# Start of the kernel: packing and turning of the per-feature constants, the first RMSNorm scale kept in PSUM, early order of work on all engines

A Trainium2 kernel in raw Bass, reviewed for correctness before it was run.

## The reference

~~~python
import jax, jax.numpy as jnp
from jax import lax
import numpy as np
D_MODEL = 1024
BATCH = 1
SEQ = 512
DEPTH = 1
DEC_BATCH = 8
DEC_SEQ = 1
PAST_LEN = 4096
PAGE_SIZE = 128
D_A = D_MODEL
D_B = D_MODEL
GROUP = 128
CONV_A_W = 31
CONV_B_W = 3
CONV_F_W = 3
D_FF = 2816
D_IN = 2 * D_A + 3 * D_B + 2 * D_MODEL
RMS_EPS = 1e-6
LN_EPS = 1e-5
kernel_name = "hybrid_conformer_shortconv_convffn_step"
def _rmsnorm(x, g):
    xf = x.astype(jnp.float32)
    r = lax.rsqrt(jnp.mean(xf * xf, axis=-1, keepdims=True) + RMS_EPS)
    return (xf * r).astype(x.dtype) * g
def _layernorm(x, g, b):
    xf = x.astype(jnp.float32)
    mu = jnp.mean(xf, axis=-1, keepdims=True)
    var = jnp.mean(jnp.square(xf - mu), axis=-1, keepdims=True)
    return ((xf - mu) * lax.rsqrt(var + LN_EPS)).astype(x.dtype) * g + b
def _causal_dwconv(u, buf, w):
    width = w.shape[0]
    full = jnp.concatenate([buf.astype(u.dtype), u], axis=1)
    out = lax.conv_general_dilated(
        full, w[:, None, :].astype(u.dtype), window_strides=(1,), padding="VALID",
        dimension_numbers=("NWC", "WIO", "NWC"), feature_group_count=u.shape[-1])
    new_buf = full[:, full.shape[1] - (width - 1):]
    return out, new_buf
def _layer(x, buf_a, buf_b, buf_f, g_mix, w_in, conv_a_w, conv_a_b, ln_a_g, ln_a_b, w_a_out,
           conv_b_w, w_b_out, w_o, g_ffn, w_up, conv_f_w, w_down):
    h = _rmsnorm(x, g_mix)
    z = jnp.einsum("btd,de->bte", h, w_in)
    splits = np.cumsum([D_A, D_A, D_B, D_B, D_B, D_MODEL]).tolist()
    a_val, a_gate, b_B, b_C, b_x, g_A, g_B = jnp.split(z, splits, axis=-1)
    u = a_val * jax.nn.sigmoid(a_gate)
    v, new_a = _causal_dwconv(u, buf_a, conv_a_w)
    v = _layernorm(v + conv_a_b, ln_a_g, ln_a_b)
    y_a = jnp.einsum("btc,cd->btd", jax.nn.silu(v), w_a_out)
    q, new_b = _causal_dwconv(b_C * b_x, buf_b, conv_b_w)
    y_b = jnp.einsum("btc,cd->btd", b_B * q, w_b_out)
    merged = jax.nn.sigmoid(g_A) * y_a + jax.nn.sigmoid(g_B) * y_b
    x = x + jnp.einsum("btd,de->bte", merged, w_o)
    h2 = _rmsnorm(x, g_ffn)
    f = jnp.einsum("btd,df->btf", h2, w_up)
    f_gate, f_up = jnp.split(f, [D_FF], axis=-1)
    f_conv, new_f = _causal_dwconv(f_gate, buf_f, conv_f_w)
    x = x + jnp.einsum("btf,fd->btd", jax.nn.silu(f_conv) * f_up, w_down)
    return x, new_a, new_b, new_f
def _trunk(x, bufs_a, bufs_b, bufs_f, g_mix, w_in, conv_a_w, conv_a_b, ln_a_g, ln_a_b, w_a_out,
           conv_b_w, w_b_out, w_o, g_ffn, w_up, conv_f_w, w_down, g_final):
    new_a, new_b, new_f = [], [], []
    for l in range(DEPTH):
        x, na, nb, nf = _layer(x, bufs_a[l], bufs_b[l], bufs_f[l], g_mix[l], w_in[l], conv_a_w[l],
                               conv_a_b[l], ln_a_g[l], ln_a_b[l], w_a_out[l], conv_b_w[l], w_b_out[l],
                               w_o[l], g_ffn[l], w_up[l], conv_f_w[l], w_down[l])
        new_a.append(na); new_b.append(nb); new_f.append(nf)
    y = _rmsnorm(x, g_final)
    return y, jnp.stack(new_a), jnp.stack(new_b), jnp.stack(new_f)
def setup_inputs(seed: int = 0) -> dict:
    key = jax.random.key(seed)
    ks = jax.random.split(key, 24)
    f32 = jnp.float32
    nrm = lambda k, shape, s: (jax.random.normal(k, shape, f32) * s)
    return {
        "x_prompt": nrm(ks[0], (BATCH, SEQ, D_MODEL), 1.0),
        "x_sample": nrm(ks[1], (DEC_BATCH, DEC_SEQ, D_MODEL), 1.0),
        "state_conv_a": nrm(ks[2], (DEPTH, DEC_BATCH, CONV_A_W - 1, D_A), 0.5),
        "state_conv_b": nrm(ks[3], (DEPTH, DEC_BATCH, CONV_B_W - 1, D_B), 0.5),
        "state_conv_ffn": nrm(ks[4], (DEPTH, DEC_BATCH, CONV_F_W - 1, D_FF), 1.0),
        "g_mix": 1.0 + nrm(ks[5], (DEPTH, D_MODEL), 0.02),
        "w_in": nrm(ks[6], (DEPTH, D_MODEL, D_IN), D_MODEL ** -0.5),
        "conv_a_w": nrm(ks[7], (DEPTH, CONV_A_W, D_A), CONV_A_W ** -0.5),
        "conv_a_b": nrm(ks[8], (DEPTH, D_A), 0.02),
        "ln_a_g": 1.0 + nrm(ks[9], (DEPTH, D_A), 0.02),
        "ln_a_b": nrm(ks[10], (DEPTH, D_A), 0.02),
        "w_a_out": nrm(ks[11], (DEPTH, D_A, D_MODEL), D_A ** -0.5),
        "conv_b_w": nrm(ks[12], (DEPTH, CONV_B_W, D_B), CONV_B_W ** -0.5),
        "w_b_out": nrm(ks[13], (DEPTH, D_B, D_MODEL), D_B ** -0.5),
        "w_o": nrm(ks[14], (DEPTH, D_MODEL, D_MODEL), D_MODEL ** -0.5),
        "g_ffn": 1.0 + nrm(ks[15], (DEPTH, D_MODEL), 0.02),
        "w_up": nrm(ks[16], (DEPTH, D_MODEL, 2 * D_FF), D_MODEL ** -0.5),
        "conv_f_w": nrm(ks[17], (DEPTH, CONV_F_W, D_FF), CONV_F_W ** -0.5),
        "w_down": nrm(ks[18], (DEPTH, D_FF, D_MODEL), D_FF ** -0.5),
        "g_final": 1.0 + nrm(ks[19], (D_MODEL,), 0.02),
    }
def reference(x_prompt, x_sample, state_conv_a, state_conv_b, state_conv_ffn, g_mix, w_in, conv_a_w,
              conv_a_b, ln_a_g, ln_a_b, w_a_out, conv_b_w, w_b_out, w_o, g_ffn, w_up, conv_f_w,
              w_down, g_final):
    dt = x_prompt.dtype
    zeros_a = jnp.zeros((DEPTH, BATCH, CONV_A_W - 1, D_A), dt)
    zeros_b = jnp.zeros((DEPTH, BATCH, CONV_B_W - 1, D_B), dt)
    zeros_f = jnp.zeros((DEPTH, BATCH, CONV_F_W - 1, D_FF), dt)
    y_prompt, pa, pb, pf = _trunk(x_prompt, zeros_a, zeros_b, zeros_f, g_mix, w_in, conv_a_w, conv_a_b,
                                  ln_a_g, ln_a_b, w_a_out, conv_b_w, w_b_out, w_o, g_ffn, w_up,
                                  conv_f_w, w_down, g_final)
    y_sample, sa, sb, sf = _trunk(x_sample, state_conv_a, state_conv_b, state_conv_ffn, g_mix, w_in,
                                  conv_a_w, conv_a_b, ln_a_g, ln_a_b, w_a_out, conv_b_w, w_b_out, w_o,
                                  g_ffn, w_up, conv_f_w, w_down, g_final)
    return (y_prompt, y_sample, pa, pb, pf, sa, sb, sf)
_drawn_inputs = setup_inputs
def setup_inputs(seed=0):
    import zlib
    import numpy as np
    out = dict(_drawn_inputs(seed))
    spreads = {}
    factors = {'conv_a_b': 4.754, 'ln_a_g': 7.707, 'ln_a_b': 8.0, 'g_ffn': 2.911, 'g_final': 2.836}
    for name, (base, spread) in spreads.items():
        noise = np.random.default_rng([zlib.crc32(name.encode()), seed]).standard_normal(out[name].shape)
        drawn = base * np.exp(spread * noise) if base else spread * noise
        out[name] = __import__('jax').numpy.asarray(drawn.astype(out[name].dtype))
    for name, factor in factors.items():
        out[name] = (out[name] * factor).astype(out[name].dtype)
    return out
~~~

## The kernel before

This version passed the check below.

Parts that the change does not touch are left out, as marked.

~~~python
from contextlib import ExitStack
import concourse.bass as bass
from concourse import mybir
P = 128
ALU = mybir.AluOpType
ACT = mybir.ActivationFunctionType
F32 = mybir.dt.float32
F32R = mybir.dt.float32r
X = mybir.AxisListType.X
RMS_EPS = 1e-6
LN_EPS = 1e-5
RING = 4
POOL_TAPS = 10
DVE_TAPS = (15, 2, 4)
START = 1
def build(nc, x_prompt, x_sample, state_a, state_b, state_f, g_mix, w_in, conv_a_w, conv_a_b, ln_a_g, ln_a_b,
          w_a_out, conv_b_w, w_b_out, w_o, g_ffn, w_up, conv_f_w, w_down, g_final,
          y_prompt, y_sample, a_prompt, b_prompt, f_prompt, a_sample, b_sample, f_sample):
    _, SEQ, D = x_prompt.shape
    B = x_sample.shape[0]
    WA, WB = conv_a_w.shape[1], conv_b_w.shape[1]
    FF = w_down.shape[1]
    KT = D // P
    FT = FF // P
    N = SEQ + B
    H = N // 2
    PADA, PADB = WA - 1, WB - 1
    TT = SEQ // P
    POOL_N, DVE_N = POOL_TAPS, sum(DVE_TAPS)
    TAP_CUTS = [sum(DVE_TAPS[:j]) for j in range(len(DVE_TAPS) + 1)]
    MIX_N = DVE_TAPS[0]
    assert POOL_N + DVE_N == WA
    assert KT == 8 and FT == 22 and WB == 3 and N % 4 == 0 and H <= 512
    C_WA, C_BA, C_LG, C_LB, C_GM, C_GF, C_WB = 0, WA, WA + 1, WA + 2, WA + 3, WA + 4, WA + 5
    C_SB = C_WB + WB
    NC = C_SB + B * PADB
    CF_W = B * PADB
    NCF = CF_W + WB
    G_MIX, G_B, G_BOUT, G_GATE, G_AOUT, G_O, G_UP = 0, 32, 40, 48, 64, 72, 80
    G_DOWN = G_UP + 2 * FT
    KSPLIT = (6, 6, 5, 5)
    KFIRST = (0, 6, 12, 17)
    S_Q, S_V, S_M, S_H, S_G = 0, 8, 16, 24, 32
    SQUARE_STEPS = {2 + j: (2 * j, 2 * j + 1) for j in range(KT // 2)}
    ROOT_STEP = KT - 1
    with ExitStack() as ctx:
        def sb(name, shape, dt=F32, stack=ctx):
            return stack.enter_context(nc.sbuf_tensor(name, shape, dt))
        def sem(name):
            return ctx.enter_context(nc.semaphore(name))
        ident = sb("ident", [P, P])
        cst = sb("cst", [P, KT, NC])
        tmp = sb("tmp", [P, 3, N])
        cx = sb("cx", [P, PADB + N])
        stat = sb("stat", [P, 24])
        raw = sb("raw", [P, RING, KT, P])
        w_hi = sb("w_hi", [P, RING, KT, P], F32R)
        w_lo = sb("w_lo", [P, RING, KT, P], F32R)
        xT = sb("xT", [P, KT, N])
        early = ExitStack()
        sb("act_tiles_0_to_7", [P, 2 * KT * N], F32R, early)
# ... lines 62 to 64 left out
        UW = PADA + N
# ... lines 66 to 68 left out
        FREE = KT * (3 * N + UW) - 2 * (FT - KT) * N
# ... lines 70 to 83 left out
        assert (TT + 3) * D + (PADA + PADB + 2 * B) * KT + 4 * P <= 2 * KT * N and (TT + 3) * D >= (2 * KT - 3) * N
        psum = ctx.enter_context(nc.psum_tensor("psum", [P, 8, 512], F32))
        uf = u[:, :, :].rearrange("p t n -> p (t n)")
        tf = tmp[:, :, :].rearrange("p t n -> p (t n)")
        vf = v[:, :, :].rearrange("p t n -> p (t n)")
        gaf = gate_a[:, :, :].rearrange("p t n -> p (t n)")
        ybf = y_b[:, :, :].rearrange("p t n -> p (t n)")
        x_tok = [vf[:, t * D:(t + 1) * D] for t in range(TT)] + [ybf[0:B, D:2 * D]]
        TOK = [(TT, B)] + [(t, P) for t in range(TT)]
        crow = ybf[0:NC, 0:D]
        rms_inv = gate_a[:, 0, :]
        unit_row = gaf[:, N:N + P]
        diag = [gaf[:, N + (t + 1) * P:N + (t + 2) * P] for t in range(TT + 1)]
        u0 = KT * UW - FREE
        frow = uf[0:NCF, 0:FF]
        rinv = uf[:, u0:u0 + N]
        up_n = uf[:, u0 + N:u0 + 2 * N]
        cst_f = uf[:, u0 + 2 * N:u0 + 2 * N + FT * NCF].rearrange("p (t c) -> p t c", c=NCF)
        s2_at = u0 + 2 * N + FT * NCF
        ssum = uf[:, s2_at:s2_at + N]
# ... lines 104 to 111 left out
        SH = B * PADA // 2
        assert SH == PADA * KT // 2
        st_row = [ap.rearrange("p (h c) -> p h c", h=2) for ap in
                  (t1[0:SH, B * WA:B * WA + 2 * P], cx[0:SH, PADB:PADB + 2 * P])]
        f_stage = [t2[:, j * P:(j + 1) * P] for j in range(3)]
        vsum = cx[:, 0:N]
        ms, rs = stat[:, 0:5], stat[:, 5:10]
        win_sum = stat[:, 10:18]
        x_in = [sem(f"x_in{t}") for t in range(TT + 1)]
        rows_in, frows_in, gf_in, state_in = sem("rows_in"), sem("frows_in"), sem("gf_in"), [sem("state_in0"), sem("state_in1")]
        raw_in = [sem(f"raw_in{s}") for s in range(RING)]
        const_set, stat_set, ident_set = sem("const_set"), sem("stat_set"), sem("ident_set")
        cst_turned, cst_done = sem("cst_turned"), sem("cst_done")
        unit_set, x_squared, x_mean, x_root, x_inv, diag_done, rms_spread, rms_copied = (
            sem(n) for n in ("unit_set", "x_squared", "x_mean", "x_root", "x_inv", "diag_done", "rms_spread", "rms_copied"))
        x_turned, xT_done, hg_done, h_hi, h_lo_even, h_lo_odd = (
            sem(n) for n in ("x_turned", "xT_done", "hg_done", "h_hi", "h_lo_even", "h_lo_odd"))
        xT_half = sem("xT_half")
        hi_done, lo_done, mm_done, evicted = sem("hi_done"), sem("lo_done"), sem("mm_done"), sem("evicted")
        act_hi, act_lo, prod_done = sem("act_hi"), sem("act_lo"), sem("prod_done")
        u_done, prod_in, pool_sum, conv_b, tail_b_done = (sem(n) for n in ("u_done", "prod_in", "pool_sum", "conv_b", "tail_b_done"))
        tap_merged = sem("tap_merged")
        dve_tap = [sem(f"dve_tap{group}") for group in range(len(DVE_TAPS))]
        a_packed, a_turned, a_staged, state_turned, win_done, win_conv, v_done = (
# ... lines 136 to 153 left out
        def summed(i, k):
            return (POOL_N - 1) * i + k + POOL_N
        def halves(ap):
            return ap.rearrange("p (a b) -> p a b", a=2)
        def tile(t, i, lo=0, hi=None):
            hi = t.shape[2] if hi is None else hi
            return t[:, bass.ds(i, 1), lo:hi].rearrange("p o n -> p (o n)")
        def scal(t, i, c):
            return t[:, bass.ds(i, 1), c:c + 1].rearrange("p o c -> p (o c)")
        def acc(s):
            return psum[:, 2 * (s % 2):2 * (s % 2) + 2, 0:H]
        stat_banks = psum[:, 6:8, 0:H]
        N0 = 2 * P
        LAST = [(0, N0), (N0, N)]
        def last_acc(part):
            lo, hi = LAST[part]
            return psum[:, 2 + part, 0:hi - lo]
        def last_tile(t):
            return psum[0:P if t < TT else B, (6, 7, 4, 5, 7)[t], 0:P]
        def kview(w, rows=None):
            w = w[0] if rows is None else w[0, rows[0]:rows[1], :]
            return w.rearrange("(k p) n -> p k n", p=P)
        wi = kview(w_in)
        COL = {"a_val": 0, "a_gate": D, "b_B": 2 * D, "b_C": 3 * D, "b_x": 4 * D, "g_A": 5 * D, "g_B": 6 * D}
        block = ctx.enter_context(nc.Block())
        @block.sync
        def _(sp):
            sp.dma_start(x_tok[TT], x_sample.rearrange("b s d -> (b s) d")).then_inc(x_in[TT], 16)
            for t in range(TT):
                if t == TT - 1:
                    for r, n, src in ((C_WA, WA, conv_a_w[0]), (C_BA, 1, conv_a_b), (C_LG, 1, ln_a_g), (C_LB, 1, ln_a_b),
                                      (C_GM, 1, g_mix), (C_GF, 1, g_ffn), (C_WB, WB, conv_b_w[0]),
                                      (C_SB, B * PADB, state_b[0].rearrange("b k c -> (b k) c"))):
                        sp.dma_start(crow[r:r + n, :], src).then_inc(rows_in, 16)
                sp.dma_start(x_tok[t], x_prompt[0, t * P:(t + 1) * P, :]).then_inc(x_in[t], 16)
            def load(g, s, src, k=KT):
                sp.wait_ge(lo_done, g - (RING - 1))
                sp.dma_start(raw[:, s, 0:k, :], src).then_inc(raw_in[s], 16)
            def pairs(first, names, w, it):
                for s in range(4):
                    c = names[s % 2] + (s // 2) * P + 2 * P * it
                    load(first + s, s, w[:, :, bass.ds(c, P)])
            for s in range(RING):
                c = (COL["a_val"], COL["a_gate"])[s % 2] + (s // 2) * P
                sp.dma_start(raw[:, s, :, :], wi[:, :, c:c + P]).then_inc(raw_in[s], 16)
            pairs(G_MIX + 4, (COL["b_C"], COL["b_x"]), wi, 0)
            with sp.Fori(1, KT // 2) as it:
                pairs(G_MIX + 8 * it, (COL["a_val"], COL["a_gate"]), wi, it)
                pairs(G_MIX + 8 * it + 4, (COL["b_C"], COL["b_x"]), wi, it)
            def plain(first, w, col):
                with sp.Fori(0, KT // RING) as it:
                    for s in range(RING):
                        load(first + RING * it + s, s, w[:, :, bass.ds(col + s * P + RING * P * it, P)])
            for old, new in ((state_a, a_sample), (state_b, b_sample), (state_f, f_sample)):
                k = old.shape[2]
                sp.dma_start(new[0, :, 0:k - 1, :], old[0, :, 1:k, :]).then_inc(old_out, 16)
            plain(G_B, wi, COL["b_B"])
            plain(G_BOUT, kview(w_b_out), 0)
# ... lines 212 to 223 left out
            for t in range(TT):
                sp.wait_ge(y_done, t + 1)
                sp.dma_start(y_prompt[0, t * P:(t + 1) * P, :], y[:, t, :]).then_inc(y_out, 16)
            sp.wait_ge(y_out, 16 * (TT + 1))
            sp.wait_ge(old_out, 16 * 3)
            sp.wait_ge(state_out, 16 * 8)
        @block.gpsimd
        def _(pool):
            pool.sem_inc(pool_sum, summed(0, 0))
            pool.memset(ident[:, :], 0.0).then_inc(ident_set, 1)
            pool.wait_ge(ident_set, 1)
            pool.affine_select(out=ident[:, :], in_=ident[:, :], compare_op=ALU.not_equal, fill=1.0, base=0,
                               pattern=[[-1, P]], channel_multiplier=1).then_inc(ident_set, 1)
            pool.memset(u[:, :, 0:PADA], 0.0).then_inc(const_set, 1)
            pool.memset(cx[:, 0:PADB], 0.0).then_inc(const_set, 1)
            pool.wait_ge(const_set, 2)
            for k in range(1, KT, 2):
                pool.wait_ge(h_hi, k + 1)
                pool.tensor_tensor(act[:, 2 * k + 1, :], h_tmp[k % 4], act[:, 2 * k, :], ALU.subtract).then_inc(h_lo_odd, 1)
            for i in range(KT):
                part = gate_a[:, i, 0:SEQ]
# ... lines 245 to 249 left out
        def _(sc):
            for started in (tail_b_done, win_done, fg_tail, silu_done, y_squared):
                sc.sem_inc(started, START)
            def hi_split(g, s, k=KT, first=False):
                if first:
                    sc.wait_ge(raw_in[s], 16)
                else:
                    sc.wait_ge(raw_in[s], (g - s) * (16 // RING) + 16)
                    sc.wait_ge(mm_done, g - (RING - 1))
                sc.activation(w_hi[:, s, 0:k, :], raw[:, s, 0:k, :], ACT.Copy).then_inc(hi_done, 1)
            def evict(g, s, out, func):
                sc.wait_ge(mm_done, g + 1)
                sc.wait_ge(evicted, out_of(g - 1))
                sc.activation(halves(out), acc(s), func).then_inc(evicted, 1)
            def act_hi_split(out, src, sem_, value, scale=None):
                sc.wait_ge(sem_, value)
                if scale is None:
                    sc.activation(out, src, ACT.Copy).then_inc(act_hi, 1)
                else:
                    sc.activation(out, src, ACT.Copy, scale=scale).then_inc(act_hi, 1)
            sc.wait_ge(stat_set, 1)
            sc.activation(rs, ms, ACT.Sqrt).then_inc(table_set, 1)
            for j, (t, n) in enumerate(TOK):
                sc.wait_ge(x_in[t], 16)
                if j > 0:
                    sc.wait_ge(x_squared, j)
                sc.activation(tf[0:n, 0:D], x_tok[t], ACT.Square, accum_out=stat[0:n, 18 + t:19 + t]).then_inc(x_squared, 1)
                sc.wait_ge(x_mean, j + 1)
                sc.activation(rs[0:n, t:t + 1], ms[0:n, t:t + 1], ACT.Sqrt).then_inc(x_root, 1)
            sc.wait_ge(cst_turned, 1)
            sc.activation(cst[:, :, :], psum[:, 6, 0:KT * NC].rearrange("p (t c) -> p t c", c=NC), ACT.Copy).then_inc(cst_done, 1)
            sc.activation(rms_inv[:, SEQ:N], psum[:, 6, KT * NC:KT * NC + B], ACT.Copy).then_inc(rms_copied, 1)
            sc.wait_ge(x_turned, TT + 1)
            sc.activation(xT[:, 0:KT // 2, SEQ - P:SEQ], psum[:, 2 * (TT % 3), :].rearrange("p (k n) -> p k n", k=4),
                          ACT.Copy).then_inc(xT_half, 1)
            sc.wait_ge(rms_spread, TT + 1)
            sc.activation(rms_inv[:, 0:SEQ], psum[:, 7, 0:SEQ], ACT.Copy).then_inc(rms_copied, 1)
            hi_split(0, 0, first=True)
            for k in range(KT):
                if k == 2:
                    hi_split(1, 1, first=True)
                sc.wait_ge(hg_done, k + 1)
                sc.activation(act[:, 2 * k, :], h_tmp[k % 4], ACT.Copy).then_inc(h_hi, 1)
            for s in range(2, RING):
                hi_split(s, s, first=True)
            sc.activation(rs, ms, ACT.Sigmoid).then_inc(table_set, 1)
            def products(i, first, last):
                for k in range(first, last):
                    if k == 0:
                        sc.wait_ge(u_done, START + i + 1)
                        out = tile(gate_a, i, 0, SEQ)
                    else:
                        sc.wait_ge(pool_sum, summed(i - 1, k))
                        out = prods[:, k - 1, :]
                    sc.activation(out, tile(u, i, k, k + SEQ), ACT.Copy, scale=scal(cst, i, C_WA + k)).then_inc(prod_in, 1)
            prod_cuts = {2: ((0, 0, 4),), 3: ((0, 4, 8),), 4: ((0, 8, POOL_N), (1, 0, 1)), 5: ((1, 1, 4),), 6: ((1, 4, 8),),
                         7: ((1, 8, POOL_N),)}
            with sc.Fori(0, KT // 2) as it:
                for s in range(8):
# ... lines 309 to 319 left out
                    if s in (5, 7):
                        sc.wait_ge(evicted, out_of(g))
                        sc.activation(tail_b[:, :, bass.ds(i, 1)].rearrange("p r o -> p (r o)"), cx[:, SEQ:SEQ + PADB + B],
                                      ACT.Copy).then_inc(tail_b_done, 1)
            def load_state(i):
                src = state_a[0].rearrange("b k c -> (b k) c")[:, i * P:(i + 1) * P]
# ... lines 326 to 328 left out
            for c, n, first in ((0, PADA, SEQ), (PADA * KT, B, PADA + SEQ)):
                sc.activation(a_pack[:, c:c + n * KT].rearrange("p (r t) -> p t r", t=KT), u[:, :, first:first + n],
                              ACT.Copy).then_inc(a_packed, 1)
            def state_tile(i):
                sc.wait_ge(state_turned, i + 1)
# ... lines 334 to 337 left out
                sc.activation(win[:, :, 0:PADA], psum[:, 4, 0:B * PADA].rearrange("p (b k) -> p b k", k=PADA),
                              ACT.Copy).then_inc(win_done, 1)
                sc.activation(win[:, :, PADA:WA].rearrange("p b k -> p (b k)"), tile(u, i, PADA + SEQ, UW),
                              ACT.Copy).then_inc(win_done, 1)
            def b_step(i, s):
                state_tile(i)
# ... lines 344 to 352 left out
            for j, n in enumerate((SH, SH, B * KT, nb + B * KT)):
                sc.activation(stage[0:n, j, :], psum[0:n, 5, j * P:(j + 1) * P], ACT.Copy).then_inc(a_staged, 1)
            rows = lambda ap: ap.rearrange("r (t c) -> (r t) c", c=P)
            last_rows = lambda ap, k: ap[0, :, k - 1, :].rearrange("b (t c) -> b t c", c=P)
# ... lines 357 to 432 left out
            with sc.Fori(0, FT // 2) as it:
                for s in range(RING):
# ... lines 435 to 437 left out
                    if s % 2 == 0:
                        sc.wait_ge(evicted, out_of(g))
                        sc.activation(tail_f[:, :, bass.ds(i, 1)].rearrange("p r o -> p (r o)"),
                                      cx[:, SEQ:SEQ + PADB + B], ACT.Copy).then_inc(fg_tail, 1)
                        sc.wait_ge(conv_f, START + 6 * i + 6)
                        sc.wait_ge(prod_done, START + 2 * KT + i)
# ... lines 444 to 450 left out
            for j in range(3):
                sc.wait_ge(f_turned, j + 1)
                n = nf if j == 0 else hb * FT
                sc.activation(f_stage[j][0:n, :], psum[0:n, 4 + j, 0:P], ACT.Copy).then_inc(f_staged, 1)
                sc.wait_ge(f_staged, j + 1)
                if j == 0:
# ... lines 457 to 495 left out
            sc.wait_ge(y_scaled, START + 2 * (KT - 1) + TT + 1)
            sc.activation(y[0:B, TT, :], y[0:B, TT, :], ACT.Copy, scale=rs[0:B, TT:TT + 1]).then_inc(y_done_sc, 1)
            sc.wait_ge(y_done_sc, 1)
            sc.dma_start(y_sample.rearrange("b s d -> (b s) d"), y[0:B, TT, :]).then_inc(y_out, 16)
        @block.vector
        def _(ve):
# ... lines 502 to 514 left out
            def out_of_psum(g, t):
                ve.wait_ge(mm_done, g + 1)
                ve.wait_ge(evicted, out_of(t - 1))
            def copy_xT(j):
                t, n = TOK[j]
                ve.wait_ge(x_turned, j + 1)
                pair = 2 * (j % 3)
                ve.tensor_scalar(xT[:, :, t * P:t * P + n].rearrange("p (b k) n -> p b k n", b=2),
                                 psum[:, pair:pair + 2, :].rearrange("p b (k n) -> p b k n", k=4)[:, :, :, 0:n],
                                 1.0, None, ALU.mult).then_inc(xT_done, 1)
            ve.memset(unit_row, 1.0).then_inc(unit_set, 1)
            ve.wait_ge(ident_set, 2)
            for j, (t, n) in enumerate(TOK):
                ve.wait_ge(x_squared, j + 1)
                ve.tensor_scalar(ms[0:n, t:t + 1], stat[0:n, 18 + t:19 + t], 1.0 / D, RMS_EPS, ALU.mult, ALU.add).then_inc(x_mean, 1)
                if 0 < j < TT:
                    copy_xT(j - 1)
                ve.wait_ge(x_root, j + 1)
                ve.reciprocal(rs[0:n, t:t + 1], rs[0:n, t:t + 1]).then_inc(x_inv, 1)
                ve.wait_ge(x_inv, j + 1)
                ve.tensor_scalar(diag[t][0:n, 0:n], ident[0:n, 0:n], rs[0:n, t:t + 1], None, ALU.mult).then_inc(diag_done, 1)
            copy_xT(TT - 1)
            ve.wait_ge(x_turned, TT + 1)
            ve.tensor_scalar(xT[:, KT // 2:KT, SEQ - P:SEQ], psum[:, 2 * (TT % 3) + 1, :].rearrange("p (k n) -> p k n", k=4),
                             1.0, None, ALU.mult).then_inc(xT_done, 1)
            ve.wait_ge(xT_done, TT + 1)
            ve.wait_ge(xT_half, 1)
            ve.wait_ge(cst_done, 1)
            ve.wait_ge(rms_copied, 2)
            ve.wait_ge(const_set, 2)
            for k in range(KT):
                if k >= 4:
                    ve.wait_ge((h_lo_even, h_lo_odd)[k % 2], k // 2 - 1)
                ve.scalar_tensor_tensor(out=h_tmp[k % 4], in0=xT[:, k, :], scalar=cst[:, k, C_GM:C_GM + 1], in1=rms_inv,
                                        op0=ALU.mult, op1=ALU.mult).then_inc(hg_done, 1)
                if k % 2 == 1:
                    ve.wait_ge(h_hi, k)
                    ve.tensor_tensor(act[:, 2 * k - 1, :], h_tmp[(k - 1) % 4], act[:, 2 * k - 2, :],
                                     ALU.subtract).then_inc(h_lo_even, 1)
            for s in range(RING):
                lo_split(s, s, first=True)
            def mix_taps(i, par, first, last):
                for k in range(first, last):
                    src, w = tile(u, i, POOL_N + k, POOL_N + k + SEQ), scal(cst, i, C_WA + POOL_N + k)
                    out = psum[:, 4 + 2 * par + k % 2, 0:SEQ]
                    if k == 0:
                        ve.wait_ge(u_done, START + i + 1)
                        ve.wait_ge(tap_merged, merged(i - 2))
                        ve.tensor_scalar(out, src, w, scal(cst, i, C_BA), ALU.mult, ALU.add).then_inc(dve_tap[0], 1)
                    elif k == 1:
                        ve.tensor_scalar(out, src, w, None, ALU.mult).then_inc(dve_tap[0], 1)
                    else:
                        ve.wait_ge(dve_tap[0], MIX_N * i + k - 1)
                        ve.scalar_tensor_tensor(out=tile(v, i, 0, SEQ) if k == MIX_N - 2 else out, in0=src, scalar=w,
                                                in1=out, op0=ALU.mult, op1=ALU.add).then_inc(dve_tap[0], 1)
                if last == MIX_N:
                    ve.wait_ge(dve_tap[0], MIX_N * i + MIX_N)
                    ve.tensor_tensor(tile(v, i, 0, SEQ), psum[:, 4 + 2 * par + (MIX_N - 1) % 2, 0:SEQ], tile(v, i, 0, SEQ),
                                     ALU.add).then_inc(tap_merged, 1)
            def taps(i, group, first, last):
                for j in range(first, last):
                    k = TAP_CUTS[group] + j
# ... lines 577 to 587 left out
            def narrow(i, out_main, out_side, w, w_c, state, s_c, done):
                for k in range(WB):
# ... lines 590 to 592 left out
                    for j, (out, src) in enumerate(((out_main, cx[:, k:k + SEQ]), (out_side, side))):
                        if k == 0:
                            ve.tensor_scalar(out, src, wk, None, ALU.mult).then_inc(done, 1)
                        else:
                            ve.wait_ge(done, START + 6 * i + 2 * k + j - 1)
# ... lines 598 to 601 left out
            def mix_steps(it, first=False):
                for s in range(8):
                    g = G_MIX + 8 * it + s
                    i = 2 * it + (s % 4) // 2
                    if s in (1, 3):
                        ve.wait_ge(evicted, out_of(g))
                        ve.tensor_tensor(tile(u, i, PADA, UW), t0, t1, ALU.mult).then_inc(u_done, 1)
                    if s in (5, 7):
                        out_of_psum(g, g)
                        ve.wait_ge(tail_b_done, START + i)
                        ve.wait_ge(conv_b, START + 6 * i)
                        ve.tensor_tensor(halves(cx[:, PADB:PADB + N]), acc(s), halves(t0), ALU.mult).then_inc(evicted, 1)
                    lo_split(g + RING, s % RING)
                    if s in (5, 7):
# ... lines 616 to 621 left out
            with ve.Fori(1, KT // 2) as it:
                mix_steps(it)
            def b_step(i, s, left=None):
                out_of_psum(G_B + i, G_B + i)
                ve.wait_ge(act_lo, START + i)
                ve.wait_ge(conv_b, START + 6 * KT)
                ve.tensor_tensor(halves(t2), acc(s), halves(tile(y_b, i)), ALU.mult).then_inc(evicted, 1)
                taps(i, 1, 0, 1)
                act_lo_split(tile(mid, 2 * i + 1), t2, tile(mid, 2 * i), S_Q + i)
                lo_split(G_B + RING + i, s)
                ve.wait_ge(win_done, START + 2 * i + 2)
                wa = cst[:, bass.ds(i, 1), C_WA:C_WA + WA].broadcast_to([P, B, WA])
                ve.tensor_tensor(win_w, win, wa, ALU.mult).then_inc(win_conv, 1)
                ve.wait_ge(win_conv, START + 3 * i + 1)
                ve.tensor_reduce(win_sum, win_w, X, ALU.add).then_inc(win_conv, 1)
                taps(i, 1, 1, DVE_TAPS[1])
                ve.wait_ge(win_conv, START + 3 * i + 2)
                ve.tensor_scalar(tile(v, i, SEQ, N), win_sum, scal(cst, i, C_BA), None, ALU.add).then_inc(win_conv, 1)
                if left is not None:
                    mix_taps(KT - 1, 1, *left)
# ... lines 642 to 735 left out
            with ve.Fori(0, FT // 2) as it:
                for s in range(RING):
# ... lines 738 to 740 left out
                    if s % 2 == 0:
                        ve.wait_ge(fg_tail, START + i)
                        ve.wait_ge(conv_f, START + 6 * i)
                        ve.wait_ge(silu_done, START + i)
                        ve.tensor_tensor(halves(cx[:, PADB:PADB + N]), acc(s), halves(rinv), ALU.mult).then_inc(evicted, 1)
                        ve.wait_ge(evicted, out_of(g))
                        narrow(i, t0[:, 0:SEQ], t0[:, SEQ:N], cst_f, CF_W, cst_f, 0, conv_f)
                        lo_split(g + RING, s)
                    else:
                        ve.tensor_tensor(halves(up_n), acc(s), halves(rinv), ALU.mult).then_inc(evicted, 1)
                        ve.wait_ge(evicted, out_of(g))
                        ve.wait_ge(silu_done, START + i + 1)
                        ve.wait_ge(act_lo, START + S_G + i)
                        ve.tensor_tensor(t2, up_n, t1, ALU.mult).then_inc(prod_done, 1)
                        lo_split(g + RING, s)
                        act_lo_split(tile(act, 2 * i + 1), t2, tile(act, 2 * i), S_G + i)
            def down_split(n, s):
                lo_split(G_DOWN + RING * n + RING + s, s, KSPLIT[s])
            def down_out(n, par):
                ve.wait_ge(mm_done, G_DOWN + RING * n + RING)
                ve.wait_ge(evicted, out_of(G_DOWN + n - 1))
                ve.wait_ge(y_turned, START + n)
                ve.tensor_tensor(halves((t0, t1)[par]), acc(par), halves(tile(xT, n)), ALU.add).then_inc(evicted, 1)
            def y_scale(n, par):
                ve.wait_ge(y_turned, START + n + 1)
                at = bass.ds(P * n, P)
                ve.tensor_tensor(y[:, 0:TT, at], psum[:, 4 + 2 * par, :].rearrange("p (t c) -> p t c", c=P),
                                 gf_row[:, at].rearrange("p (o c) -> p o c", o=1).broadcast_to([P, TT, P]),
                                 ALU.mult).then_inc(y_scaled, 1)
                ve.tensor_tensor(y[0:B, TT, at], psum[0:B, 5 + 2 * par, 0:P], gf_row[0:B, at], ALU.mult).then_inc(y_scaled, 1)
            ve.memset(y_sq, 1.0).then_inc(y_sq_set, 1)
            for s in range(RING - 1):
# ... lines 773 to 786 left out
            def last_out_of(part, lo, hi):
                at = LAST[part][0]
                ve.wait_ge(last_part, part + 1)
                ve.tensor_tensor(t1[:, lo:hi], last_acc(part)[:, lo - at:hi - at], xT[:, KT - 1, lo:hi], ALU.add).then_inc(last_out, 1)
            def last_scale(t):
                n = P if t < TT else B
                ve.wait_ge(y_squared, START + (TT + 1) * (KT - 1) + t + 1)
                ve.tensor_tensor(y[0:n, t, D - P:D], last_tile(t), gf_row[0:n, D - P:D], ALU.mult).then_inc(y_scaled, 1)
            def last_root(n, lo, hi):
                ve.wait_ge(y_squared, START + (TT + 1) * (KT - 1) + hi)
                ve.tensor_reduce(stat[:, 18 + lo:18 + hi], y_sq[:, lo:hi, :], X, ALU.add).then_inc(y_sum, 1)
                ve.wait_ge(y_sum, n)
                ve.tensor_scalar(ms[:, lo:hi], stat[:, 18 + lo:18 + hi], 1.0 / D, RMS_EPS, ALU.mult, ALU.add).then_inc(y_stat, 1)
                last_scale(hi - 1)
                ve.wait_ge(y_root, n)
# ... lines 802 to 807 left out
            for t in (0, 1):
                ve.tensor_scalar(y[:, t, :], y[:, t, :], rs[:, t:t + 1], None, ALU.mult).then_inc(y_done, 1)
            last_out_of(1, N0, N0 + P)
            last_out_of(1, N0 + P, N)
            last_scale(2)
            last_scale(3)
            last_root(2, 2, TT + 1)
            for t in (2, 3):
                ve.tensor_scalar(y[:, t, :], y[:, t, :], rs[:, t:t + 1], None, ALU.mult).then_inc(y_done, 1)
        @block.tensor
        def _(pe):
            pe.sem_inc(y_turned, START)
            def spread_rms(j):
                t, n = TOK[j]
                pe.wait_ge(diag_done, j + 1)
                out = psum[:, 7, t * P:(t + 1) * P] if t < TT else psum[:, 6, KT * NC:KT * NC + B]
                pe.matmul(out, unit_row[0:n, :], diag[t][0:n, 0:n], start=True, stop=True).then_inc(rms_spread, 1)
            pe.wait_ge(ident_set, 2)
            pe.wait_ge(unit_set, 1)
            for j, (t, n) in enumerate(TOK):
                pe.wait_ge(x_in[t], 16)
                if j >= 3:
                    pe.wait_ge(xT_done, j - 2)
                for k in range(KT):
                    last = pe.transpose(psum[:, 2 * (j % 3) + k // 4, (k % 4) * P:(k % 4) * P + n],
                                        x_tok[t][:, k * P:(k + 1) * P], ident[0:n, 0:n])
                last.then_inc(x_turned, 1)
                if j > 0:
                    spread_rms(j - 1)
                if j == TT - 1:
                    pe.wait_ge(rows_in, 16 * 8)
                    for k in range(KT):
                        last = pe.transpose(psum[:, 6, k * NC:(k + 1) * NC], crow[:, k * P:(k + 1) * P], ident[0:NC, 0:NC])
                    last.then_inc(cst_turned, 1)
            spread_rms(TT)
            def hi_pass(s, rhs, a, j, k, start):
                for part in range(2):
                    for h in range(2):
                        pe.matmul(a[:, h, :], w_hi[:, s, j, :], rhs[:, 2 * k + part, h * H:(h + 1) * H],
                                  start=start and part == 0, stop=False)
            def lo_pass(s, rhs, a, j, k, stop):
                for h in range(2):
                    last = pe.matmul(a[:, h, :], w_lo[:, s, j, :], rhs[:, 2 * k, h * H:(h + 1) * H], start=False, stop=stop)
                return last
            def unit(g, s, rhs, t=None, dst=None, ks=range(KT), first=True, final=True, done=None,
                     midway=None):
                t = g if t is None else t
# ... lines 855 to 864 left out
                            lo_pass(s, rhs, a, jj, ks[jj], False)
                        if midway is not None:
                            midway()
                    if done is not None:
                        pe.wait_ge(*done(k))
                    hi_pass(s, rhs, a, j, k, first and j == 0)
                lo_pass(s, rhs, a, end, ks[end], final).then_inc(mm_done, 1)
            def first_units():
                a = [psum[:, 2 * s:2 * s + 2, 0:H] for s in range(2)]
                pe.wait_ge(rms_copied, 2)
                pe.wait_ge(xT_done, TT + 1)
                for k in range(KT):
                    pe.wait_ge((h_lo_even, h_lo_odd)[k % 2], k // 2 + 1)
                    for s in range(2):
                        if k == 0:
                            pe.wait_ge(hi_done, s + 1)
                        hi_pass(s, act, a[s], k, k, k == 0)
                for s in range(2):
                    pe.wait_ge(lo_done, s + 1)
                    for k in range(KT):
                        last = lo_pass(s, act, a[s], k, k, k == KT - 1)
                    last.then_inc(mm_done, 1)
            def mean_over_features(src):
                for h in range(2):
                    last = pe.matmul(psum[:, 6 + h, 0:H], ones, src[:, h * H:(h + 1) * H], start=True, stop=True)
                return last
            def tiles_from(a):
# ... lines 892 to 898 left out
            def b_unit(i, s):
# ... lines 900 to 902 left out
                for h in range(2):
                    last = pe.transpose(psum[:, 4, h * SH:(h + 1) * SH], st_row[i % 2][:, h, :], ident[0:SH, 0:SH])
                last.then_inc(state_turned, 1)
            for s in range(RING):
                b_unit(s, s)
            pe.wait_ge(a_packed, 2)
            pe.wait_ge(tail_b_done, START + KT)
            for j, src in enumerate((a_pack[:, 0:SH], a_pack[:, SH:2 * SH], a_pack[:, 2 * SH:],
                                     tail_b[:, :, :].rearrange("p r t -> p (r t)"))):
                pe.transpose(psum[0:src.shape[1], 5, j * P:(j + 1) * P], src, ident[:, :]).then_inc(a_turned, 1)
            for s in range(RING):
                b_unit(RING + s, s)
# ... lines 915 to 926 left out
            for step in range(KT):
                unit(G_GATE + step, step % RING, act, midway={min(SQUARE_STEPS): mean, ROOT_STEP: variance}.get(step))
                if step == min(SQUARE_STEPS) + 1:
                    pe.wait_ge(frows_in, 32)
                    pe.wait_ge(win_done, START + 2 * KT)
                    for k in range(FT):
                        last = pe.transpose(psum[:, 4, k * NCF:(k + 1) * NCF], frow[:, k * P:(k + 1) * P], ident[0:NCF, 0:NCF])
                    last.then_inc(frow_turned, 1)
            with pe.Fori(KT // RING, 2 * KT // RING) as it:
                for s in range(RING):
# ... lines 937 to 953 left out
            for j, (c, n) in enumerate(((0, nf), (nf, hb), (nf + hb, hb))):
                if j == 2:
                    pe.wait_ge(var_eps, 2)
                pe.transpose(psum[0:n, 4 + j, 0:P], tail[:, c:c + n], ident[:, :]).then_inc(f_turned, 1)
            def turn(n, par):
                pe.wait_ge(evicted, out_of(G_DOWN + n))
                src = (t0, t1)[par]
                for t in range(TT):
                    pe.transpose(psum[:, 4 + 2 * par, t * P:(t + 1) * P], src[:, t * P:(t + 1) * P], ident[:, :])
                pe.transpose(psum[0:B, 5 + 2 * par, 0:P], src[:, SEQ:N], ident[:, :]).then_inc(y_turned, 1)
            def down(n, par, turned=None):
                for s in range(RING):
                    unit(G_DOWN + RING * n + s, s, act, t=G_DOWN + n, dst=par,
# ... lines 967 to 1011 left out
_INS = ['x_prompt', 'x_sample', 'state_conv_a', 'state_conv_b', 'state_conv_ffn', 'g_mix', 'w_in', 'conv_a_w',
        'conv_a_b', 'ln_a_g', 'ln_a_b', 'w_a_out', 'conv_b_w', 'w_b_out', 'w_o', 'g_ffn', 'w_up', 'conv_f_w',
        'w_down', 'g_final']
def kernel(**inputs):
# ... lines 1016 to 1021 left out
    for name in _INS:
        a = np.ascontiguousarray(inputs[name])
        arrays[f"in_{name}"] = a
        args.append(nc.dram_tensor(f"in_{name}", a.shape, mb.dt.from_np(a.dtype), kind="ExternalInput").ap())
# ... lines 1026 to 1031 left out
    for i, shape in enumerate(outs):
        args.append(nc.dram_tensor(f"out_{i}", shape, mb.dt.float32, kind="ExternalOutput").ap())
# ... lines 1034 to 1037 left out
~~~

## The change

The change shortens the path to the first matmuls. Only `g_mix` is loaded and turned early, into its own small tile `gm`. The other per-feature constants arrive as 128-wide rows after the first two weight tiles and are turned by four transposes in the middle of the first units. The inverse RMS stays in PSUM banks 6 and 7, where the vector engine reads it directly, so two ScalarE copies go away. Dummy transposes keep the tensor engine busy while it waits, and the last copies into `xT` move ahead of the last reciprocal.

~~~diff
--- before.py
+++ after.py
@@ -30,9 +30,9 @@
     TAP_CUTS = [sum(DVE_TAPS[:j]) for j in range(len(DVE_TAPS) + 1)]
     MIX_N = DVE_TAPS[0]
     assert POOL_N + DVE_N == WA
     assert KT == 8 and FT == 22 and WB == 3 and N % 4 == 0 and H <= 512
-    C_WA, C_BA, C_LG, C_LB, C_GM, C_GF, C_WB = 0, WA, WA + 1, WA + 2, WA + 3, WA + 4, WA + 5
+    C_WA, C_BA, C_LG, C_LB, C_GF, C_WB = 0, WA, WA + 1, WA + 2, WA + 3, WA + 4
     C_SB = C_WB + WB
     NC = C_SB + B * PADB
     CF_W = B * PADB
     NCF = CF_W + WB
@@ -48,8 +48,9 @@
             return stack.enter_context(nc.sbuf_tensor(name, shape, dt))
         def sem(name):
             return ctx.enter_context(nc.semaphore(name))
         ident = sb("ident", [P, P])
+        gm = sb("gm", [P, KT])
         cst = sb("cst", [P, KT, NC])
         tmp = sb("tmp", [P, 3, N])
         cx = sb("cx", [P, PADB + N])
         stat = sb("stat", [P, 24])
@@ -89,10 +90,12 @@
         gaf = gate_a[:, :, :].rearrange("p t n -> p (t n)")
         ybf = y_b[:, :, :].rearrange("p t n -> p (t n)")
         x_tok = [vf[:, t * D:(t + 1) * D] for t in range(TT)] + [ybf[0:B, D:2 * D]]
         TOK = [(TT, B)] + [(t, P) for t in range(TT)]
-        crow = ybf[0:NC, 0:D]
-        rms_inv = gate_a[:, 0, :]
+        crow = [ybf[:, j * P:(j + 1) * P] for j in range(4)]
+        CROWS = [P, P, KT * (C_SB - C_LG), P]
+        assert KT * WA + KT == 2 * P and B * PADB * KT == P and KT * NC <= 512
+        gm_row = ybf[0:KT, 4 * P:5 * P]
         unit_row = gaf[:, N:N + P]
         diag = [gaf[:, N + (t + 1) * P:N + (t + 2) * P] for t in range(TT + 1)]
         u0 = KT * UW - FREE
         frow = uf[0:NCF, 0:FF]
@@ -117,14 +120,15 @@
         vsum = cx[:, 0:N]
         ms, rs = stat[:, 0:5], stat[:, 5:10]
         win_sum = stat[:, 10:18]
         x_in = [sem(f"x_in{t}") for t in range(TT + 1)]
+        gm_in, gm_turned, gm_set = sem("gm_in"), sem("gm_turned"), sem("gm_set")
         rows_in, frows_in, gf_in, state_in = sem("rows_in"), sem("frows_in"), sem("gf_in"), [sem("state_in0"), sem("state_in1")]
         raw_in = [sem(f"raw_in{s}") for s in range(RING)]
         const_set, stat_set, ident_set = sem("const_set"), sem("stat_set"), sem("ident_set")
         cst_turned, cst_done = sem("cst_turned"), sem("cst_done")
-        unit_set, x_squared, x_mean, x_root, x_inv, diag_done, rms_spread, rms_copied = (
-            sem(n) for n in ("unit_set", "x_squared", "x_mean", "x_root", "x_inv", "diag_done", "rms_spread", "rms_copied"))
+        unit_set, x_squared, x_mean, x_root, x_inv, diag_done, rms_spread = (
+            sem(n) for n in ("unit_set", "x_squared", "x_mean", "x_root", "x_inv", "diag_done", "rms_spread"))
         x_turned, xT_done, hg_done, h_hi, h_lo_even, h_lo_odd = (
             sem(n) for n in ("x_turned", "xT_done", "hg_done", "h_hi", "h_lo_even", "h_lo_odd"))
         xT_half = sem("xT_half")
         hi_done, lo_done, mm_done, evicted = sem("hi_done"), sem("lo_done"), sem("mm_done"), sem("evicted")
@@ -162,8 +166,9 @@
             return t[:, bass.ds(i, 1), c:c + 1].rearrange("p o c -> p (o c)")
         def acc(s):
             return psum[:, 2 * (s % 2):2 * (s % 2) + 2, 0:H]
         stat_banks = psum[:, 6:8, 0:H]
+        rms_inv = psum[:, 6:8, :].rearrange("p b n -> p (b n)")[:, 0:N]
         N0 = 2 * P
         LAST = [(0, N0), (N0, N)]
         def last_acc(part):
             lo, hi = LAST[part]
@@ -178,14 +183,12 @@
         block = ctx.enter_context(nc.Block())
         @block.sync
         def _(sp):
             sp.dma_start(x_tok[TT], x_sample.rearrange("b s d -> (b s) d")).then_inc(x_in[TT], 16)
+            feature_rows = lambda ap: ap.rearrange("r (t c) -> (r t) c", c=P)
             for t in range(TT):
-                if t == TT - 1:
-                    for r, n, src in ((C_WA, WA, conv_a_w[0]), (C_BA, 1, conv_a_b), (C_LG, 1, ln_a_g), (C_LB, 1, ln_a_b),
-                                      (C_GM, 1, g_mix), (C_GF, 1, g_ffn), (C_WB, WB, conv_b_w[0]),
-                                      (C_SB, B * PADB, state_b[0].rearrange("b k c -> (b k) c"))):
-                        sp.dma_start(crow[r:r + n, :], src).then_inc(rows_in, 16)
+                if t == 0:
+                    sp.dma_start(gm_row, feature_rows(g_mix)).then_inc(gm_in, 16)
                 sp.dma_start(x_tok[t], x_prompt[0, t * P:(t + 1) * P, :]).then_inc(x_in[t], 16)
             def load(g, s, src, k=KT):
                 sp.wait_ge(lo_done, g - (RING - 1))
                 sp.dma_start(raw[:, s, 0:k, :], src).then_inc(raw_in[s], 16)
@@ -195,8 +198,16 @@
                     load(first + s, s, w[:, :, bass.ds(c, P)])
             for s in range(RING):
                 c = (COL["a_val"], COL["a_gate"])[s % 2] + (s // 2) * P
                 sp.dma_start(raw[:, s, :, :], wi[:, :, c:c + P]).then_inc(raw_in[s], 16)
+                if s == 1:
+                    taps_a = feature_rows(conv_a_w[0])
+                    sp.dma_start(crow[0], taps_a[0:P, :]).then_inc(rows_in, 16)
+                    sp.dma_start(crow[1][0:KT * WA - P, :], taps_a[P:KT * WA, :]).then_inc(rows_in, 16)
+                    sp.dma_start(crow[1][KT * WA - P:P, :], feature_rows(conv_a_b)).then_inc(rows_in, 16)
+                    for r, n, src in ((C_LG, 1, ln_a_g), (C_LB, 1, ln_a_b), (C_GF, 1, g_ffn), (C_WB, WB, conv_b_w[0])):
+                        sp.dma_start(crow[2][KT * (r - C_LG):KT * (r - C_LG + n), :], feature_rows(src)).then_inc(rows_in, 16)
+                    sp.dma_start(crow[3], feature_rows(state_b[0].rearrange("b k c -> (b k) c"))).then_inc(rows_in, 16)
             pairs(G_MIX + 4, (COL["b_C"], COL["b_x"]), wi, 0)
             with sp.Fori(1, KT // 2) as it:
                 pairs(G_MIX + 8 * it, (COL["a_val"], COL["a_gate"]), wi, it)
                 pairs(G_MIX + 8 * it + 4, (COL["b_C"], COL["b_x"]), wi, it)
@@ -275,20 +286,18 @@
                     sc.wait_ge(x_squared, j)
                 sc.activation(tf[0:n, 0:D], x_tok[t], ACT.Square, accum_out=stat[0:n, 18 + t:19 + t]).then_inc(x_squared, 1)
                 sc.wait_ge(x_mean, j + 1)
                 sc.activation(rs[0:n, t:t + 1], ms[0:n, t:t + 1], ACT.Sqrt).then_inc(x_root, 1)
-            sc.wait_ge(cst_turned, 1)
-            sc.activation(cst[:, :, :], psum[:, 6, 0:KT * NC].rearrange("p (t c) -> p t c", c=NC), ACT.Copy).then_inc(cst_done, 1)
-            sc.activation(rms_inv[:, SEQ:N], psum[:, 6, KT * NC:KT * NC + B], ACT.Copy).then_inc(rms_copied, 1)
             sc.wait_ge(x_turned, TT + 1)
             sc.activation(xT[:, 0:KT // 2, SEQ - P:SEQ], psum[:, 2 * (TT % 3), :].rearrange("p (k n) -> p k n", k=4),
                           ACT.Copy).then_inc(xT_half, 1)
-            sc.wait_ge(rms_spread, TT + 1)
-            sc.activation(rms_inv[:, 0:SEQ], psum[:, 7, 0:SEQ], ACT.Copy).then_inc(rms_copied, 1)
             hi_split(0, 0, first=True)
             for k in range(KT):
-                if k == 2:
+                if k == 1:
                     hi_split(1, 1, first=True)
+                if k == KT - 1:
+                    sc.wait_ge(cst_turned, 1)
+                    sc.activation(cst[:, :, :], psum[:, 5, 0:KT * NC].rearrange("p (c t) -> p t c", t=KT), ACT.Copy).then_inc(cst_done, 1)
                 sc.wait_ge(hg_done, k + 1)
                 sc.activation(act[:, 2 * k, :], h_tmp[k % 4], ACT.Copy).then_inc(h_hi, 1)
             for s in range(2, RING):
                 hi_split(s, s, first=True)
@@ -524,36 +533,42 @@
                                  1.0, None, ALU.mult).then_inc(xT_done, 1)
             ve.memset(unit_row, 1.0).then_inc(unit_set, 1)
             ve.wait_ge(ident_set, 2)
             for j, (t, n) in enumerate(TOK):
+                if j == 1:
+                    ve.wait_ge(gm_turned, 1)
+                    ve.tensor_scalar(gm[:, :], psum[:, 6, 0:KT], 1.0, None, ALU.mult).then_inc(gm_set, 1)
+                if j == TT:
+                    copy_xT(TT - 1)
                 ve.wait_ge(x_squared, j + 1)
                 ve.tensor_scalar(ms[0:n, t:t + 1], stat[0:n, 18 + t:19 + t], 1.0 / D, RMS_EPS, ALU.mult, ALU.add).then_inc(x_mean, 1)
                 if 0 < j < TT:
                     copy_xT(j - 1)
+                if j == TT:
+                    ve.wait_ge(x_turned, TT + 1)
+                    ve.tensor_scalar(xT[:, KT // 2:KT, SEQ - P:SEQ], psum[:, 2 * (TT % 3) + 1, :].rearrange("p (k n) -> p k n", k=4),
+                                     1.0, None, ALU.mult).then_inc(xT_done, 1)
                 ve.wait_ge(x_root, j + 1)
                 ve.reciprocal(rs[0:n, t:t + 1], rs[0:n, t:t + 1]).then_inc(x_inv, 1)
                 ve.wait_ge(x_inv, j + 1)
                 ve.tensor_scalar(diag[t][0:n, 0:n], ident[0:n, 0:n], rs[0:n, t:t + 1], None, ALU.mult).then_inc(diag_done, 1)
-            copy_xT(TT - 1)
-            ve.wait_ge(x_turned, TT + 1)
-            ve.tensor_scalar(xT[:, KT // 2:KT, SEQ - P:SEQ], psum[:, 2 * (TT % 3) + 1, :].rearrange("p (k n) -> p k n", k=4),
-                             1.0, None, ALU.mult).then_inc(xT_done, 1)
             ve.wait_ge(xT_done, TT + 1)
             ve.wait_ge(xT_half, 1)
-            ve.wait_ge(cst_done, 1)
-            ve.wait_ge(rms_copied, 2)
+            ve.wait_ge(gm_set, 1)
+            ve.wait_ge(rms_spread, TT + 1)
             ve.wait_ge(const_set, 2)
             for k in range(KT):
                 if k >= 4:
                     ve.wait_ge((h_lo_even, h_lo_odd)[k % 2], k // 2 - 1)
-                ve.scalar_tensor_tensor(out=h_tmp[k % 4], in0=xT[:, k, :], scalar=cst[:, k, C_GM:C_GM + 1], in1=rms_inv,
+                ve.scalar_tensor_tensor(out=h_tmp[k % 4], in0=xT[:, k, :], scalar=gm[:, k:k + 1], in1=rms_inv,
                                         op0=ALU.mult, op1=ALU.mult).then_inc(hg_done, 1)
                 if k % 2 == 1:
                     ve.wait_ge(h_hi, k)
                     ve.tensor_tensor(act[:, 2 * k - 1, :], h_tmp[(k - 1) % 4], act[:, 2 * k - 2, :],
                                      ALU.subtract).then_inc(h_lo_even, 1)
             for s in range(RING):
                 lo_split(s, s, first=True)
+            ve.wait_ge(cst_done, 1)
             def mix_taps(i, par, first, last):
                 for k in range(first, last):
                     src, w = tile(u, i, POOL_N + k, POOL_N + k + SEQ), scal(cst, i, C_WA + POOL_N + k)
                     out = psum[:, 4 + 2 * par + k % 2, 0:SEQ]
@@ -819,28 +834,32 @@
             pe.sem_inc(y_turned, START)
             def spread_rms(j):
                 t, n = TOK[j]
                 pe.wait_ge(diag_done, j + 1)
-                out = psum[:, 7, t * P:(t + 1) * P] if t < TT else psum[:, 6, KT * NC:KT * NC + B]
-                pe.matmul(out, unit_row[0:n, :], diag[t][0:n, 0:n], start=True, stop=True).then_inc(rms_spread, 1)
+                pe.matmul(rms_inv[:, t * P:t * P + n], unit_row[0:n, :], diag[t][0:n, 0:n], start=True, stop=True).then_inc(rms_spread, 1)
             pe.wait_ge(ident_set, 2)
             pe.wait_ge(unit_set, 1)
+            def warm(n, bank):
+                for _ in range(n):
+                    pe.transpose(psum[:, bank, 2 * P:3 * P], ident[:, :], ident[:, :])
+            warm(8, 7)
             for j, (t, n) in enumerate(TOK):
                 pe.wait_ge(x_in[t], 16)
                 if j >= 3:
                     pe.wait_ge(xT_done, j - 2)
                 for k in range(KT):
                     last = pe.transpose(psum[:, 2 * (j % 3) + k // 4, (k % 4) * P:(k % 4) * P + n],
                                         x_tok[t][:, k * P:(k + 1) * P], ident[0:n, 0:n])
                 last.then_inc(x_turned, 1)
-                if j > 0:
-                    spread_rms(j - 1)
-                if j == TT - 1:
-                    pe.wait_ge(rows_in, 16 * 8)
-                    for k in range(KT):
-                        last = pe.transpose(psum[:, 6, k * NC:(k + 1) * NC], crow[:, k * P:(k + 1) * P], ident[0:NC, 0:NC])
-                    last.then_inc(cst_turned, 1)
+                if j == 0:
+                    pe.wait_ge(gm_in, 16)
+                    pe.transpose(psum[:, 6, 0:KT], gm_row, ident[0:KT, 0:KT]).then_inc(gm_turned, 1)
+            pe.wait_ge(gm_set, 1)
+            for j in range(TT):
+                spread_rms(j)
+            warm(4, 5)
             spread_rms(TT)
+            warm(6, 5)
             def hi_pass(s, rhs, a, j, k, start):
                 for part in range(2):
                     for h in range(2):
                         pe.matmul(a[:, h, :], w_hi[:, s, j, :], rhs[:, 2 * k + part, h * H:(h + 1) * H],
@@ -870,16 +889,21 @@
                     hi_pass(s, rhs, a, j, k, first and j == 0)
                 lo_pass(s, rhs, a, end, ks[end], final).then_inc(mm_done, 1)
             def first_units():
                 a = [psum[:, 2 * s:2 * s + 2, 0:H] for s in range(2)]
-                pe.wait_ge(rms_copied, 2)
+                pe.wait_ge(xT_half, 1)
                 pe.wait_ge(xT_done, TT + 1)
                 for k in range(KT):
                     pe.wait_ge((h_lo_even, h_lo_odd)[k % 2], k // 2 + 1)
                     for s in range(2):
                         if k == 0:
                             pe.wait_ge(hi_done, s + 1)
                         hi_pass(s, act, a[s], k, k, k == 0)
+                    if k == KT // 2 - 1:
+                        pe.wait_ge(rows_in, 16 * 8)
+                        for j, n in enumerate(CROWS):
+                            last = pe.transpose(psum[:, 5, sum(CROWS[:j]):sum(CROWS[:j]) + n], crow[j][0:n, :], ident[0:n, 0:n])
+                        last.then_inc(cst_turned, 1)
                 for s in range(2):
                     pe.wait_ge(lo_done, s + 1)
                     for k in range(KT):
                         last = lo_pass(s, act, a[s], k, k, k == KT - 1)
~~~

## The check

The check is the build for the chip, then a run in the instruction-level simulator with its race detector on. The run must end, and the outputs must be finite and agree with the reference within bounds. The ways it can end:

A. it passes
B. a data race: two accesses to the same memory (SBUF, PSUM or DRAM) that nothing orders, a PSUM bank conflict among them
C. a semaphore race: a wait that different increments can meet, or an increment or clear that is not ordered with a wait and can change what the wait sees
D. deadlock or hang: instructions wait on each other for ever, whether the build finds the cycle, the simulator stops, or the run times out
E. NaN or inf turns up in an output or on the way
F. wrong values: finite, but they differ from the reference by more than the check allows
G. a read of memory that was never written or still holds another tile's data, or an access out of bounds
H. the build refuses the kernel: no space, an operand or instruction that the hardware rules do not allow, or a check of the builder such as low-precision accumulation
I. the chip stops the program with an error

## The review, before the run

**Constant layout.** `C_SB` is 38 and `NC` is 54, so `KT * NC` is 432 columns, inside one bank. `CROWS` is 128, 128, 48, 128, which also sums to 432. `feature_rows` puts row r, tile t at 8r+t. The taps fill 248 rows and the bias lands at 120..127 of `crow[1]`, which is row 248 = 8·31. `C_LG` starts at 256, `C_WB` at 280 and `C_SB` at 304. The read `"p (c t) -> p t c"` undoes exactly this order. Every row that is transposed has been written.

**DMA counts.** `rows_in` gets 1 + 2 + 4 + 1 = 8 increments of 16, and PE waits for `16 * 8`. `gm_in` has one DMA. In `ybf`, `crow` takes columns 0..511, `gm_row` 512..639 and the sample tokens 1024..2047, so they do not overlap.

**Longer life of `crow`.** The rows are now read after `h_tmp` has begun to be written. `y_b` tiles are next written by the mix steps, behind the moved `ve.wait_ge(cst_done, 1)`. The definition of `h_tmp` is not shown. If it lay in `y_b`, this would be a race. `tmp` with `cx`, or `v`, is the likelier home.

**Banks 6 and 7.** `gm` is transposed into bank 6 and read after `gm_turned`. PE waits for `gm_set` before the spread matmuls. Tokens 0..511 fill bank 6, and the 8 samples land at bank 7, columns 0..7, so no matmul crosses a bank. Each `start=True` clears bits and not data, as in the old bank 7. DVE waits for `rms_spread` 5. Only one input of `scalar_tensor_tensor` is in PSUM, and DVE may read across banks. The next writer is `mix_taps` with par 1, on DVE, far behind.

**Bank 5.** Transposes of token group j=2 fill banks 4 and 5, and `copy_xT(2)` reads them. `warm(4, 5)` overwrites bank 5 with no direct wait for `xT_done` 3. PE has waited for `diag_done` 4, however, and that instruction follows `copy_xT(2)` on DVE. VectorE is a strict FIFO. The passing version already needs its increments in order: `ve.wait_ge(dve_tap[0], MIX_N * i + k - 1)` picks out tap k-2 while tap k-1 may be in flight. The read is therefore complete. Later, the constants go in after both warm runs in PE order, ACT copies after `cst_turned`, and `mix_taps` writes bank 5 after `cst_done`.

**Banks 0 to 3.** `first_units` now waits for `xT_half` 1 and `xT_done` 5, which covers the ACT read of bank 2 and the DVE reads of 0, 1 and 3. DVE makes 4 + 1 increments.

**Deadlock.** ACT stops at k=7 for `cst_turned`. PE reaches that after k=3, which needs `h_lo_odd` 2, `h_lo_even` 2, `h_hi` 4 and `hi_done` 2. Of these, `h_hi` 4 and `hi_done` 2 come earlier on ACT, and the other two need nothing later from ACT. From ACT, DVE needs only `h_hi` 7 to finish its loop, then `lo_split` follows the remaining `hi_split`. In the token loop, `x_turned` 5 needs `xT_done` 2, which DVE gives at j=2. `gm_turned` depends only on DMA, `ident`, `unit_set` and the first transposes. No cycle.

**Use of constants.** `products` on ACT reads `cst` after `u_done`, which DVE gives after its `cst_done` wait, so the write is ordered. `gm` is guarded by `gm_set` on DVE itself.

**Space and numerics.** `gm` adds 32 bytes per partition and `cst` loses 32. The net two extra semaphores are few. The scale values are the same fp32 numbers without a copy. The warm transposes read only `ident`, after `ident_set` 2, and nothing reads their columns before they are overwritten.

**Least trusted:** `warm(4, 5)` against `copy_xT(2)`, ordered only through DVE program order, together with the unseen place of `h_tmp`.

Chances: A 84%, B 7%, C 1%, D 2%, E 1%, F 2%, G 1%, H 2%, I 0%.

Forecast: A.

## The result

The version passed the check. It also gave the right result on a Trainium2 chip.

## Why

The check passed and the chip result was right. No earlier try and no run with a part left out is shown, so every slip below is worked out from the code and was not run.

**Constant layout.** With `C_SB` = 38 and `NC` = 54, `feature_rows` puts constant row r, feature tile t, at transposed column 8r + t. The four pieces in `CROWS` (128, 128, 48, 128) fill 432 columns of bank 5 in that order. ACT reads them back with `"p (c t) -> p t c"`. Keeping the old `"p (t c) -> p t c"` would have kept every shape legal and scrambled the constants.

**RMS scale in PSUM.** `rms_inv` is now a flat view of banks 6 and 7. Tokens 0 to 511 fill bank 6 and the eight samples take columns 0 to 7 of bank 7, so no spread matmul straddles a bank. DVE waits with `ve.wait_ge(rms_spread, TT + 1)` for all five matmuls. Only `in1` of the `scalar_tensor_tensor` lies in PSUM, which keeps the one-PSUM-input limit given in the Trainium skill's "PSUM — Partial Sum Buffer".

**Bank 6 used twice.** It first holds the turned `g_mix`. DVE copies that out and raises `gm_set`, and PE has `pe.wait_ge(gm_set, 1)` before the spreads. A second chain covers the same point: `spread_rms(1)` is the first of the spreads to write bank 6, and its `diag_done` 2 follows the copy on DVE.

**Bank 5 used three times.** Token group 2 is copied out by `copy_xT(2)` in DVE trip j = 3, ahead of that trip's `diag`. PE waits for `diag_done` 4 inside `spread_rms(3)`, and only then runs `warm(4, 5)`. Placing that call ahead of the spread loop would have removed this order. The constant transposes follow both warm runs on PE, and ACT reads after `cst_turned`.

**Banks 0 to 3.** The deleted wait on `rms_copied` also covered ACT's read of bank 2. `pe.wait_ge(xT_half, 1)` now does so directly. A chain through DVE's own `xT_half` wait and `h_lo_even` covers it too.

**No cycle around `cst`.** In `first_units`, PE turns the rows after its k = 3 pass. That pass needs `h_lo_odd` 2 from GpSimd, which needs `h_hi` 4 from ACT. ACT waits for `cst_turned` only at k = 7, after seven `h_hi` increments. A wait at or before ACT's k = 3 would have closed a cycle: ACT ahead of its `h_hi` 4, GpSimd ahead of its second `h_lo_odd`, and PE ahead of the transposes.

The DVE wait on `cst_done` had to move as well. In its old place it stood before the first `hg_done`. ACT needs `hg_done` 1 at k = 0, and its `cst_done` comes later, at k = 7, so both engines would have stopped. It now stands after the `lo_split` loop.

**Longer life of `crow`.** The rows stay in `y_b` until PE's k = 3 step, while DVE already writes `h_tmp`. The place of `h_tmp` is left out above. The race detector found no conflict and the values agreed, which shows that the two did not clash in this run, but not where `h_tmp` lies.

The evidence does not settle which of the doubled waits are needed, or whether the warm transposes save any time.

## On a chip

A simulator pass leaves open whether bank 5 really is free when PE's warm transposes start, since that rests on VectorE finishing `copy_xT(2)` before the later `diag`; the Trainium skill's "PSUM — Partial Sum Buffer" calls that queue a strict FIFO and says a real collision raises an error and can return wrong data. The chip run shown gave the right result, but it does not measure how much margin any of these orders has.

## The review in hindsight

The forecast was right. Two steps decided it. The first was the layout count: "`C_SB` is 38 and `NC` is 54, so `KT * NC` is 432 columns", carried through to the `(c t)` read. The second was the deadlock trace: "PE reaches that after k=3, which needs `h_lo_odd` 2, `h_lo_even` 2, `h_hi` 4 and `hi_done` 2."

The bank 5 doubt was closed in the right way, by finding that `diag_done` 4 comes after `copy_xT(2)` on DVE and by pointing to a wait in the passing version that already relies on in-order completion.

One step was thin. "`tmp` with `cx`, or `v`, is the likelier home" is a guess about `h_tmp`, and the review named it among its least trusted points. The printed lines could not settle it.

The review also stated the new place of the `cst_done` wait without noting that the old place would have deadlocked with ACT's late copy. That does not affect the forecast.

## What to carry to other kernels

When a transfer is moved later, recheck every wait on it, keep each one ahead of the first use of the data, and trace each engine from the old and the new place: a wait left ahead of an increment that the producer needs closes a cycle. When a semaphore is deleted, list every access it ordered, including those it covered only by program order, and name the wait that covers each one now. When rows are repacked, compute the column of one element on the writing side and on the reading side, because a wrong split order can keep all shapes legal.
